# A change to a kernel

A Trainium2 kernel in Tile. Each change is traced through the code before it is run; then its result is given, and at the end why.

## The inputs

From the reference program:

~~~python
D_MODEL = 1024
BATCH = 1
SEQ = 256
DEPTH = 2
D_MIX = D_MODEL
SB_WIDTH = D_MIX // 2
CONV_WIDTH = D_MIX - SB_WIDTH
SB_HEAD_DIM = 64
SB_HEADS = SB_WIDTH // SB_HEAD_DIM
CONV_K = 3
Q_BLOCK = 128
D_FF = 7 * D_MODEL // 2
N_EXPERTS = 8
TOP_K = 2
D_PLE = 256
N_DENSE = (DEPTH + 1) // 2
N_MOE = DEPTH // 2
D_IN_PROJ = 3 * SB_WIDTH + 3 * CONV_WIDTH
EPS = 1e-6
kernel_name = "hybrid_stickbreak_shortconv_moe_ple"
_drawn_inputs = setup_inputs
def setup_inputs(seed: int = 0) -> dict:
    key = jax.random.key(seed)
    ks = jax.random.split(key, 24)
    def nrm(k, shape, scale):
        return jax.random.normal(k, shape, jnp.float32) * scale
    def gain(k, shape):
        return 1.0 + 0.02 * jax.random.normal(k, shape, jnp.float32)
    return {
        "x": nrm(ks[0], (BATCH, SEQ, D_MODEL), 1.0),
        "p": nrm(ks[1], (DEPTH, BATCH, SEQ, D_PLE), 1.0),
        "mix_norm_g": gain(ks[2], (DEPTH, D_MODEL)),
        "w_in": nrm(ks[3], (DEPTH, D_MODEL, D_IN_PROJ), D_MODEL ** -0.5),
        "q_norm_g": gain(ks[4], (DEPTH, SB_HEAD_DIM)),
        "k_norm_g": gain(ks[5], (DEPTH, SB_HEAD_DIM)),
        "conv_w": nrm(ks[6], (DEPTH, CONV_K, CONV_WIDTH), CONV_K ** -0.5),
        "conv_b": nrm(ks[7], (DEPTH, CONV_WIDTH), 0.02),
        "attn_out_g": gain(ks[8], (DEPTH, SB_WIDTH)),
        "conv_out_g": gain(ks[9], (DEPTH, CONV_WIDTH)),
        "w_o": nrm(ks[10], (DEPTH, D_MIX, D_MODEL), D_MIX ** -0.5),
        "ffn_norm_g": gain(ks[11], (DEPTH, D_MODEL)),
        "dense_w1": nrm(ks[12], (N_DENSE, D_MODEL, D_FF), D_MODEL ** -0.5),
        "dense_w3": nrm(ks[13], (N_DENSE, D_MODEL, D_FF), D_MODEL ** -0.5),
        "dense_w2": nrm(ks[14], (N_DENSE, D_FF, D_MODEL), D_FF ** -0.5),
        "router_w": nrm(ks[15], (N_MOE, D_MODEL, N_EXPERTS), D_MODEL ** -0.5),
        "moe_w1": nrm(ks[16], (N_MOE, N_EXPERTS, D_MODEL, D_FF), D_MODEL ** -0.5),
        "moe_w3": nrm(ks[17], (N_MOE, N_EXPERTS, D_MODEL, D_FF), D_MODEL ** -0.5),
        "moe_w2": nrm(ks[18], (N_MOE, N_EXPERTS, D_FF, D_MODEL), D_FF ** -0.5),
        "ple_norm_g": gain(ks[19], (DEPTH, D_MODEL)),
        "ple_gate_w": nrm(ks[20], (DEPTH, D_MODEL, D_MODEL), D_MODEL ** -0.5),
        "ple_proj_w": nrm(ks[21], (DEPTH, D_PLE, D_MODEL), D_PLE ** -0.5),
    }
def setup_inputs(seed=0):
    import zlib
    import numpy as np
    out = dict(_drawn_inputs(seed))
    spreads = {}
    factors = {'q_norm_g': 3.925,
     'k_norm_g': 7.594,
     'attn_out_g': 2.98,
     'conv_out_g': 2.71,
     'ple_norm_g': 29.512,
     'ffn_norm_g': 3.111}
    for name, (base, spread) in spreads.items():
        noise = np.random.default_rng([zlib.crc32(name.encode()), seed]).standard_normal(out[name].shape)
        drawn = base * np.exp(spread * noise) if base else spread * noise
        out[name] = __import__('jax').numpy.asarray(drawn.astype(out[name].dtype))
    for name, factor in factors.items():
        out[name] = (out[name] * factor).astype(out[name].dtype)
    return out
~~~

## The kernel

This version passes the check below. Parts that the changes do not touch are left out, as marked.

~~~python
from contextlib import ExitStack
import concourse.bass as bass
import concourse.tile as tile
from concourse import mybir
from concourse._compat import with_exitstack
F32 = mybir.dt.float32
BF16 = mybir.dt.bfloat16
F32R = mybir.dt.float32r
I32 = mybir.dt.int32
AF = mybir.ActivationFunctionType
ALU = mybir.AluOpType
AX = mybir.AxisListType
PSUM = bass.MemoryType.PSUM
P = 128
D = 1024
S = 256
NT = S // P
KD = D // P
NE = 8
NH = 8
DH = 64
NB = 7
PART = 1024
NPART = 5
LOADS = 13
EMB = 2
SPB = 2
EPS = 1e-6
G_MIX, G_FFN, G_PLE = 0, 16, 32
G_ATT, G_CONV = 48, 56
C_W, C_B = 64, 88
G_Q, G_K = 96, 98
ROUTER = 100
NPAR = 164
C_ID, C_LT, C_IOTA, C_E = 0, 128, 256, 384
NCONST = 448
@with_exitstack
def trunk(ctx: ExitStack, tc: tile.TileContext, a, out):
    nc = tc.nc
    pool = lambda name, bufs=1, **k: ctx.enter_context(tc.tile_pool(name=name, bufs=bufs, **k))
    const = pool("const")
    state = pool("state")
    rawp = pool("rawp", 14)
    wp = pool("wp", NPART)
    xp = pool("xp", 1)
    small = pool("small", 2)
    junkp = pool("junkp", 1)
    acc = pool("acc", 4, space=PSUM)
    mm = pool("mm", 2, space=PSUM)
    tp = pool("tp", 2, space=PSUM)
    tc.keep_in_program_order(nc.scalar.preload_act_table_set("natural_log_exp_and_others"))
    par = const.tile([P, NPAR], F32, name="par")
    nc.sync.dma_start(par, a["par"])
    cst = const.tile([P, NCONST], F32, name="cst")
# ... lines 55 to 58 left out
    mhalf = const.tile([P, 8], F32, name="mhalf")
    nc.vector.memset(mhalf, -0.5)
    gtr = const.tile([P, P], F32R, name="gtr")
    onesr = const.tile([P, P], F32R, name="onesr")
    one1 = const.tile([P, 1], F32, name="one1")
    nc.vector.memset(one1, 1.0)
    gqk = const.tile([P, 2], F32, name="gqk")
    nc.vector.scalar_tensor_tensor(gqk, par[:, G_Q:G_Q + 2], 0.125, par[:, G_K:G_K + 2],
                                   op0=ALU.mult, op1=ALU.mult)
    h = [state.tile([P, D], F32, name=f"h{t}") for t in range(NT)]
    def load(src, w=2048, n=1):
        raw = rawp.tile([P, w], F32, tag="raw", name="raw")
        for i in range(n):
            cs = slice(i * w // n, (i + 1) * w // n)
            nc.sync.dma_start(raw[:, cs], src[:, cs])
        return raw
    def split(raw, w=PART, pieces=1, eng=nc.vector):
        wh = wp.tile([P, w], F32R, tag="wh", name="wh")
        wl = wp.tile([P, w], F32R, tag="wl", name="wl")
        n = w // pieces
        for i in range(pieces):
            cs = slice(i * n, (i + 1) * n)
            nc.scalar.copy(wh[:, cs], raw[:, cs])
            eng.tensor_sub(wl[:, cs], raw[:, cs], wh[:, cs].bitcast(F32))
        return wh, wl
    def emb(l):
        return [(a["pT"][l].rearrange("p k s -> p (k s)"), S), (a["w_p"][l], D)]
    plan = []
    for l in range(2):
# ... lines 88 to 98 left out
    for i, x in enumerate(plan):
        if isinstance(x, list):
            flat += x[:4] + late
            late = x[4:]
            if i + 1 == len(plan) or not isinstance(plan[i + 1], list):
                flat += late
                late = []
        else:
            flat.append(x)
    plan = flat
    parts = [(x, c) for x in plan for c in range(-(-x[0].shape[-1] // PART))]
    ready = []
    raws = {}
    used = [0]
    pieces = [2]
    ahead = [NPART]
    def loads(upto):
        for i in range(len(ready), min(upto, len(parts))):
            (src, n), c = parts[i]
            if i not in raws:
                w = src.shape[-1]
                raw = load(src, w, 2 if i < 4 else 1)
                for j in range(-(-w // PART)):
                    raws[i + j] = raw[:, j * PART:min(w, (j + 1) * PART)]
    def prepare(upto, eng=nc.vector):
        loads(upto)
        while len(ready) < min(upto, len(parts)):
            i = len(ready)
            n = parts[i][0][1]
            raw = raws.pop(i)
            ready.append([x.rearrange("p (k n) -> p k n", n=n) for x in split(raw, raw.shape[-1], pieces[0], eng)])
    def weights(src=None, n=None, once=False, keep=0):
        if src is not None:
            width = src.shape[-1]
            raw = load(src, width)
            pw = min(width, PART)
            p = [[x.rearrange("p (k n) -> p k n", n=n) for x in split(raw[:, c:c + pw], pw)]
                 for c in range(0, width, pw)]
        else:
            (src, n), _ = parts[used[0]]
            i0, m = used[0], -(-src.shape[-1] // PART)
            used[0] += m
# ... lines 141 to 145 left out
        def at(k):
            c = k // kp
            if once and c not in seen:
                seen.add(c)
                if c:
                    prepare(i0 + c + ahead[0])
            return [x[:, k % kp, :] for x in p[c]]
        return at
    def mm3(ps, lh, ll, rh, rl, start, stop):
        nc.tensor.matmul(ps, ll, rh, start=start, stop=False)
        nc.tensor.matmul(ps, lh, rl, start=False, stop=False)
        nc.tensor.matmul(ps, lh, rh, start=False, stop=stop)
    def rstd(dst, ss, n):
        ms = small.tile(list(ss.shape), F32, tag="ms", name="ms")
        nc.vector.tensor_scalar(ms, ss, 1.0 / n, EPS, op0=ALU.mult, op1=ALU.add)
        nc.gpsimd.tensor_tensor(dst, ms, mhalf[:, 0:ss.shape[-1]], op=ALU.pow)
    class TokenRstd:
        def __init__(self, src=None):
            self.src = src or h
            self.ss = small.tile([P, 2, NT], F32, tag="ss", name="ss")
            self.r = None
        def part(self, n):
            for t in range(NT):
                junk = junkp.tile([P, 512], BF16, tag="junk", name="junk")
                nc.scalar.activation(junk, self.src[t][:, n * 512:(n + 1) * 512], AF.Square,
                                     accum_out=self.ss[:, n, t:t + 1])
        def done(self):
            nc.vector.tensor_add(self.ss[:, 0, :], self.ss[:, 0, :], self.ss[:, 1, :])
            self.r = small.tile([P, NT], F32, tag="r", name="r")
            rstd(self.r, self.ss[:, 0, :], D)
    def scaled_split(dh, dl, src, g):
        nc.scalar.activation(dh, src, AF.Identity, scale=g)
        nc.vector.scalar_tensor_tensor(dl, src, g, dh.bitcast(F32), op0=ALU.mult, op1=ALU.subtract)
    def x_tiles(raw=False):
        return [rawp.tile([P, KD, S], F32R, tag="raw", name=n) if raw else xp.tile([P, KD, S], F32R, tag=n, name=n)
                for n in ("xh", "xl")]
    class Transposed:
        def __init__(self, g0, other=(mm, "mm"), raw=False, src=None):
            self.g0, self.other, self.src = g0, other, src or h
            self.h, self.l = x_tiles(raw)
            self.rs = TokenRstd(self.src)
        def step(self, k):
            pts = []
            for kk, (pl, tag) in enumerate(((tp, "t"), self.other)):
                pts.append(pl.tile([P, 512], F32, tag=tag, name="pt"))
                for t in range(NT):
                    nc.tensor.transpose(pts[kk][:, t * P:(t + 1) * P],
                                        self.src[t][:, (k + kk) * P:(k + kk + 1) * P], ident)
            for kk in range(2):
                scaled_split(self.h[:, k + kk, :], self.l[:, k + kk, :], pts[kk][:, 0:S],
                             par[:, self.g0 + k + kk:self.g0 + k + kk + 1])
        def rest(self):
            self.step(4)
            self.step(6)
            if ahead[0] < NPART:
                ahead[0] = NPART
                prepare(used[0] - 2 + NPART)
            self.rs.part(0)
            self.rs.part(1)
            self.rs.done()
    def run(chunks, between=()):
        between = dict(between)
        for i, c in enumerate(chunks):
            c()
            for f in between.get(i, ()):
                f()
    def gemm_tokens(xh, xl, k0s, pss, done, srcs=None, first=False, final=False):
        chunks = []
        held = {}
        def chunk(i, t, ks=range(4)):
            if t == 0 and 0 in ks:
                held[i] = weights(*((srcs[i], 512) if srcs is not None else ()))
            if i == 0 and t == 0 and 0 in ks:
                held["ps"] = pss()
            ts = slice(t * P, (t + 1) * P)
            for k in ks:
                kk = k0s[i] + k
                mm3(held["ps"][t], xh[:, kk, ts], xl[:, kk, ts], *held[i](k),
                    start=(i == 0 and k == 0), stop=(i == len(k0s) - 1 and k == 3))
            if i == len(k0s) - 1 and 3 in ks:
                done(t, held["ps"][t])
        def halves(i, t):
            if i == 0:
                held["c"] = [held["ps"][t], *pss(1)]
            for c in range(2):
                cs = slice(c * S, (c + 1) * S)
                ps = held["c"][c][:, 0:S]
                for k in range(4):
                    kk = k0s[i] + k
                    mm3(ps, xh[:, kk, t * P:(t + 1) * P], xl[:, kk, t * P:(t + 1) * P], *[x[:, cs] for x in held[i](k)],
                        start=(i == 0 and k == 0), stop=(i == len(k0s) - 1 and k == 3))
                if i == len(k0s) - 1:
                    done(t, [ps, ps], (c,))
        def both(i):
            for k in range(4):
                for t in range(NT):
                    chunk(i, t, (k,))
        for i in range(len(k0s)):
            if i == 0 and first:
                chunks += [lambda: both(0), lambda: None]
                continue
            for t in range(NT):
                f = halves if final and t == NT - 1 else chunk
                chunks.append(lambda i=i, t=t, f=f: f(i, t))
        return chunks
    def banks(name, pl=acc, tag="acc"):
        return lambda n=NT: [pl.tile([P, 512], F32, tag=tag, name=name) for _ in range(n)]
    def mixer(l, xt, after):
        with tc.tile_pool(name="att", bufs=2) as ap, tc.tile_pool(name="att1", bufs=1) as a1:
            if l == 0:
                xh, xl = x_tiles()
                rs = TokenRstd()
                xsq = rawp.tile([P, KD, S], F32, tag="raw", name="xsq")
                raw = rawp.tile([P, 4, 512], F32, tag="raw", name="raw")
                xr = rawp.tile([P, KD, S], F32, tag="raw", name="xr")
                ready.extend([wp.tile([P, 2, 512], F32R, tag=n, name=n) for n in ("wh", "wl")] for _ in range(2))
# ... lines 262 to 266 left out
                for k in range(KD):
                    scaled_split(xh[:, k, :], xl[:, k, :], xr[:, k, :], par[:, G_MIX + k:G_MIX + k + 1])
                    if k < 4:
                        wh, wl = [x[:, k % 2, :] for x in ready[k // 2]]
                        nc.scalar.copy(wh, raw[:, k, :])
                        nc.vector.tensor_sub(wl, raw[:, k, :], wh.bitcast(F32))
                    nc.gpsimd.tensor_mul(xsq[:, k, :], xr[:, k, :], xr[:, k, :])
# ... lines 274 to 278 left out
            qk = rawp.tile([P, 2, 4, S], F32, tag="raw", name="qk")
            qT, kT = qk[:, 0], qk[:, 1]
            vg = {}
            def v_g():
                if not vg:
                    t = rawp.tile([P, 2, 1024], F32, tag="raw", name="vg")
                    vg["v"] = t[:, 0].rearrange("p (t d) -> p t d", t=NT)
                    vg["g"] = t[:, 1].rearrange("p (c s) -> p c s", c=4)
                return vg["v"], vg["g"]
            qn = rawp.tile([P, 2 * NT, 512], F32, tag="raw", name="qn")
            def tokens_in():
                pq = tp.tile([P, 512], F32, tag="t", name="pq")
                for t in range(NT):
                    nc.tensor.matmul(pq[:, t:t + 1], xsq[:, 0, t * P:(t + 1) * P], one1, start=True, stop=True)
                rs.r = small.tile([P, NT], F32, tag="r", name="r")
                rstd(rs.r, pq[:, 0:NT], D)
                nc.sync.dma_start(cst, a["cst"])
            def consts():
                gt = rawp.tile([P, P], F32, tag="raw", name="gt")
                nc.sync.dma_start(gt, a["gt"])
                nc.gpsimd.tensor_copy(gtr, gt)
                nc.gpsimd.tensor_copy(onesr, one1.broadcast_to([P, P]))
            def load_h():
                for t in range(NT):
                    nc.sync.dma_start(h[t], a["x"][t])
            def qkv_done(j):
                def done(t, ps):
# ... lines 306 to 311 left out
                    s8 = small.tile([P, NH], F32, tag="s8", name="s8")
                    nc.vector.reduce_sum(s8, n.rearrange("p (a d) -> p a d", d=DH), axis=AX.X)
                    r8 = small.tile([P, NH], F32, tag="r8", name="r8")
# ... lines 315 to 320 left out
            def head_T(j, t):
                def go():
                    pt = tp.tile([P, 512], F32, tag="t", name="pt")
                    n = qn[:, j * NT + t, :]
                    for c in range(4):
                        nc.tensor.transpose(pt[:, c * P:(c + 1) * P], n[:, c * P:(c + 1) * P], ident)
                    pv = pt.rearrange("p (c q) -> p c q", q=P)
                    if j == 0:
                        nc.vector.tensor_copy(qT[:, :, t * P:(t + 1) * P], pv)
                    else:
                        nc.scalar.activation(kT[:, :, t * P:(t + 1) * P], pv, AF.Identity, scale=gqk[:, l:l + 1])
                return go
            rbc = a1.tile([P, S], F32, tag="rbc", name="rbc")
            r2bc = a1.tile([P, S], F32, tag="r2bc", name="r2bc")
            def spread():
                rb = a1.tile([P, NT, P], F32, tag="bs", name="rb")
                prb = tp.tile([P, 512], F32, tag="t", name="prb")
                for t in range(NT):
                    nc.vector.tensor_scalar(rb[:, t, :], onesr.bitcast(F32), rs.r[:, t:t + 1], None, op0=ALU.mult)
                    nc.tensor.matmul(prb[:, t * P:(t + 1) * P], rb[:, t, :], ident, start=True, stop=True)
                nc.scalar.copy(rbc, prb[:, 0:S])
                nc.scalar.activation(r2bc, prb[:, 0:S], AF.Square)
            mh, ml = x_tiles(True)
            sqs = [a1.tile([P, S], F32, tag=f"sqs{i}", name="sqs") for i in range(2)]
            def mixed(i, k, src):
                gcol = (G_ATT, G_CONV)[i] + l * 4 + k
                scaled_split(mh[:, i * 4 + k, :], ml[:, i * 4 + k, :], src, par[:, gcol:gcol + 1])
                if k == 0:
                    nc.scalar.activation(sqs[i], src, AF.Square)
                else:
                    sq = ap.tile([P, S], F32, tag="sqk", name="sqk", bufs=1)
                    nc.scalar.activation(sq, src, AF.Square)
                    nc.gpsimd.tensor_add(sqs[i], sqs[i], sq)
            mask = lt.rearrange("p (o q) -> p o q", o=1).broadcast_to([P, 2, P])
            hd = {}
            def scores(i):
                hp, hs = i // 2, slice(i % 2 * DH, (i % 2 + 1) * DH)
                z = acc.tile([P, 512], F32, tag="acc", name="z")
                nc.tensor.matmul(z[:, 0:S], kT[hs, hp, 0:P], qT[hs, hp, :], start=True, stop=True)
                nc.tensor.matmul(z[:, S:S + P], kT[hs, hp, P:S], qT[hs, hp, P:S], start=True, stop=True)
                zz = z[:, 0:384]
                tt = ap.tile([P, 384], F32, tag="tt", name="tt", bufs=6)
# ... lines 363 to 365 left out
                sp = ap.tile([P, 3, P], F32, tag="sp", name="sp", bufs=SPB)
# ... lines 367 to 369 left out
                sph = ap.tile([P, 3, P], F32R, tag="sph", name="sph")
                nc.scalar.copy(sph, sp)
                spl = ap.tile([P, 3, P], F32R, tag="spl", name="spl")
                nc.gpsimd.tensor_sub(spl, sp, sph.bitcast(F32))
                nc.vector.scalar_tensor_tensor(tt, zz, 0.0, tt, op0=ALU.min, op1=ALU.subtract)
                hd[i] = (sph, spl, tt)
            def weigh(i):
                sph, spl, lb = hd[i]
                later = acc.tile([P, 512], F32, tag="acc", name="later")
                for n, x in enumerate((spl, sph)):
                    nc.tensor.matmul(later[:, 0:384], gtr, x.rearrange("p c q -> p (c q)"),
                                     start=(n == 0), stop=False)
                for n, x in enumerate((spl, sph)):
                    nc.tensor.matmul(later[:, P:S], onesr, x[:, 2, :], start=False, stop=(n == 1))
                nc.vector.tensor_sub(lb, lb, later[:, 0:384])
                nc.scalar.activation(lb, lb, AF.Exp)
# ... lines 386 to 388 left out
            def values(i):
                hp, hs = i // 2, slice(i % 2 * DH, (i % 2 + 1) * DH)
                w = hd.pop(i)
                v = vg["v"]
                if i % 2 == 0:
                    hd["po"] = tp.tile([P, 512], F32, tag="t", name="po")
                po = hd["po"]
                hc = slice(i * DH, (i + 1) * DH)
                nc.tensor.matmul(po[hs, 0:S], v[:, 0, hc], w.rearrange("p c q -> p (c q)")[:, 0:S],
                                 start=True, stop=False)
                nc.tensor.matmul(po[hs, P:S], v[:, 1, hc], w[:, 2, :], start=False, stop=True)
                if i % 2 == 1:
                    mixed(0, hp, po[:, 0:S])
            held = {}
            def conv_chunk(j, c):
                if c % 2 == 0:
                    held["w"] = weights()
                ps = mm.tile([P, 512], F32, tag="mm", name="pu")
                ms = slice(c % 2 * P, (c % 2 + 1) * P)
                for k in range(KD):
                    wh, wl = held["w"](k)
# ... lines 410 to 416 left out
                else:
                    bs = a1.tile([P, S], F32, tag="bs", name="bs")
                    nc.vector.tensor_mul(bs, ps[:, 0:S], rbc)
                    cv = ap.tile([P, S], F32, tag="cv", name="cv")
# ... lines 421 to 432 left out
            for j in range(3):
                cs = gemm_tokens(xh, xl, (0, 4), banks("pj"), qkv_done(j), first=(l == 0 and j == 0))
                chunks += cs
            for j in range(3):
                for c in range(4):
# ... lines 438 to 459 left out
            def part_rstd(i):
                pss_ = tp.tile([P, 512], F32, tag="t", name="pss")
                for t in range(NT):
                    nc.tensor.matmul(pss_[:, t:t + 1], sqs[i][:, t * P:(t + 1) * P], one1,
                                     start=True, stop=True)
                rm[i] = small.tile([P, NT], F32, tag=f"rm{i}", name="rm")
                rstd(rm[i], pss_[:, 0:NT], 512)
                while wait:
                    wait.pop(0)()
            def out_done(i, n):
                def done(t, ps):
                    def add():
                        hn = h[t][:, n * 512:(n + 1) * 512]
                        nc.vector.scalar_tensor_tensor(hn, ps, rm[i][:, t:t + 1], hn, op0=ALU.mult, op1=ALU.add)
                    if rm[i] is None:
                        wait.append(add)
                    else:
                        add()
                return done
            part = lambda i, n: gemm_tokens(mh, ml, (i * 4,), banks("po"), out_done(i, n))
            (c0, c1), (c2, c3), (c4, c5), (c6, c7) = part(0, 0), part(0, 1), part(1, 0), part(1, 1)
            c0(); c1()
            part_rstd(0)
# ... lines 483 to 489 left out
            c7()
            return nxt
    def hidden_T(m, fp):
        pt = tp.tile([P, 512], F32, tag="t", name="pt")
        for c in range(4):
            nc.tensor.transpose(pt[:, c * P:(c + 1) * P], m[:, c * P:(c + 1) * P], ident)
        th = fp.tile([P, 4, P], F32R, tag="th", name="th")
        tl = fp.tile([P, 4, P], F32R, tag="tl", name="tl")
        pv = pt.rearrange("p (c q) -> p c q", q=P)
        nc.scalar.copy(th, pv)
        nc.vector.tensor_sub(tl, pv, th.bitcast(F32))
        return th, tl
    def dense(l, xt, fill, nxt):
        with tc.tile_pool(name="ffn", bufs=4) as fp:
            xh, xl = xt.h, xt.l
            accs = [[None] * 2 for _ in range(NT)]
            def down_part(b, hf, hts, w, n, t):
                if accs[t][n] is None:
                    accs[t][n] = acc.tile([P, 512], F32, tag="acc", name="y")
                th, tl = hts[t]
                for c in range(2):
                    mm3(accs[t][n], th[:, hf * 2 + c, :], tl[:, hf * 2 + c, :],
                        *[x[:, n * 512:(n + 1) * 512] for x in w(c)],
                        start=(b == 0 and hf == 0 and c == 0),
                        stop=(b == NB - 1 and hf == 1 and c == 1))
            def down(b, hf, hts):
                w = weights()
                for n in range(2):
                    for t in range(NT):
                        down_part(b, hf, hts, w, n, t)
            prev = None
            for b in range(NB):
                ss = {}
                ms = {}
                def gate_done(t, ps):
                    ss[t] = fp.tile([P, 512], F32, tag="s", name="s", bufs=2)
                    nc.scalar.activation(ss[t], ps, AF.Silu, scale=xt.rs.r[:, t:t + 1])
                def up_done(t, ps):
                    ms[t] = fp.tile([P, 512], F32, tag="m", name="m", bufs=2)
                    nc.vector.scalar_tensor_tensor(ms[t], ps, xt.rs.r[:, t:t + 1], ss[t],
                                                   op0=ALU.mult, op1=ALU.mult)
# ... lines 531 to 542 left out
                hts = [hidden_T(ms[0], fp)]
                down(b - 1, 1, prev)
                if b == NB - 1:
                    fill[0]()
                hts.append(hidden_T(ms[1], fp))
                prev = hts
            for f in fill[1:]:
                f()
            w = [weights(), weights()]
            x = None
            for n in range(2):
                for t in range(NT):
                    for hf in range(2):
                        down_part(NB - 1, hf, prev, w[hf], n, t)
                    if n == 1:
                        if x is None:
                            x = nxt()
                        x.step(t * 2)
                for t in range(NT):
                    hn = h[t][:, n * 512:(n + 1) * 512]
                    nc.vector.tensor_add(hn, hn, accs[t][n])
            return x
    class Parts:
        def __init__(self):
            self.hh = rawp.tile([P, NT, D], F32R, tag="raw", name="hh")
            self.hl = rawp.tile([P, NT, D], F32R, tag="raw", name="hl")
        def part(self, n, t):
            cs = slice(n * 512, (n + 1) * 512)
            nc.scalar.copy(self.hh[:, t, cs], h[t][:, cs])
            nc.vector.tensor_sub(self.hl[:, t, cs], h[t][:, cs], self.hh[:, t, cs].bitcast(F32))
    class Route:
        def __init__(self, l):
            self.l = l
            self.rs = TokenRstd()
            self.split = Parts()
            self.hT = xp.tile([P, KD, S], F32, tag="xh", name="hT")
            self.lg = [mm.tile([P, 512], F32, tag="mm", name="plg") for _ in range(NT)]
            self.rg = const.tile([P, KD, NE], F32, tag="rg", name="rg")
            nc.vector.tensor_mul(self.rg, par[:, ROUTER:ROUTER + 64].rearrange("p (k e) -> p k e", e=NE),
                                 par[:, G_FFN + l * 8:G_FFN + l * 8 + 8]
                                 .rearrange("p (k o) -> p k o", o=1).broadcast_to([P, KD, NE]))
            self.bits = const.tile([P, 2, P], BF16, tag="bits", name="bits")
            nc.vector.tensor_copy(self.bits[:, 0, :], lt)
            nc.vector.tensor_copy(self.bits[:, 1, :], onesr.bitcast(F32))
        def half(self, n, t):
            pt = tp.tile([P, 4, P], F32, tag="t", name="pt")
            for k in range(4):
                nc.tensor.transpose(pt[:, k, :], h[t][:, (n * 4 + k) * P:(n * 4 + k + 1) * P], ident)
            ts = slice(t * P, (t + 1) * P)
            if t == 0:
                nc.scalar.copy(self.hT[:, n * 4:n * 4 + 4, ts], pt)
            else:
                nc.vector.tensor_copy(self.hT[:, n * 4:n * 4 + 4, ts], pt)
        def step(self, k):
            self.half(0, k // 2)
        def logits(self, n, t):
            for k in range(n * 4, n * 4 + 4):
                nc.tensor.matmul(self.lg[t][:, 0:NE], self.hT[:, k, t * P:(t + 1) * P], self.rg[:, k, :],
                                 start=(k == 0), stop=(k == KD - 1))
        def choose(self, mp, rp):
            self.mp, self.rp = mp, rp
            sh4 = [P, NT, NE, NE]
            lg = rp.tile([P, NT, NE], F32, tag="lg", name="lg")
            nc.scalar.copy(lg[:, 0, :], self.lg[0][:, 0:NE])
            nc.vector.tensor_copy(lg[:, 1, :], self.lg[1][:, 0:NE])
            own = lg.rearrange("p t (e o) -> p t e o", o=1).broadcast_to(sh4)
            oth = lg.rearrange("p t (o f) -> p t o f", o=1).broadcast_to(sh4)
            big = rp.tile(sh4, F32, tag="big", name="big")
            eq = rp.tile(sh4, F32, tag="eq", name="eq")
            nc.vector.tensor_tensor(eq, oth, own, op=ALU.is_equal)
            nc.vector.tensor_tensor(big, oth, own, op=ALU.is_gt)
            eqf = eq.rearrange("p t e f -> p t (e f)")
            nc.vector.tensor_mul(eqf, eqf, cst[:, C_E:C_E + 64].rearrange("p (o x) -> p o x", o=1)
                                 .broadcast_to([P, NT, 64]))
            nc.vector.tensor_add(big, big, eq)
            rank = rp.tile([P, NT, NE], F32, tag="rank", name="rank")
            nc.vector.reduce_sum(rank, big, axis=AX.X)
            sel = mp.tile([P, NT, NE], F32, tag="sel", name="sel")
            selb = rp.tile([P, NT, NE], BF16, tag="selb", name="selb")
            nc.vector.tensor_single_scalar(selb, rank, 1.5, op=ALU.is_lt)
            nc.vector.tensor_single_scalar(sel, rank, 1.5, op=ALU.is_lt)
            pp = tp.tile([P, 512], F32, tag="t", name="ppos")
            ltb, oneb = self.bits[:, 0, :], self.bits[:, 1, :]
            nc.tensor.matmul(pp[:, 0:8], ltb, selb[:, 0, :], start=True, stop=True)
            nc.tensor.matmul(pp[:, 8:16], ltb, selb[:, 1, :], start=True, stop=False)
            nc.tensor.matmul(pp[:, 8:16], oneb, selb[:, 0, :], start=False, stop=True)
            nc.tensor.matmul(pp[:, 16:24], oneb, selb[:, 0, :], start=True, stop=False)
            nc.tensor.matmul(pp[:, 16:24], oneb, selb[:, 1, :], start=False, stop=True)
            pos = mp.tile([P, NT, NE], F32, tag="pos", name="pos")
            nc.vector.tensor_copy(pos.rearrange("p t e -> p (t e)"), pp[:, 0:16])
            self.sel, self.pos, self.lgs, self.cnts = sel, pos, lg, pp
        def counts(self):
            cmax = self.rp.tile([P, 1], F32, tag="cmax", name="cmax")
            nc.vector.reduce_max(cmax, self.cnts[:, 16:24], axis=AX.X)
            self.cnt = self.mp.tile([P, 1], I32, tag="cnt", name="cnt")
            nc.vector.tensor_copy(self.cnt, cmax)
        def gates(self):
            mp, rp, r, lg = self.mp, self.rp, self.rs.r, self.lgs
            bc = lambda c: c.rearrange("p (t o) -> p t o", o=1).broadcast_to([P, NT, NE])
            self.r = mp.tile([P, NT], F32, tag="rk", name="rk")
            nc.vector.tensor_copy(self.r, r)
            nc.vector.tensor_mul(lg, lg, bc(r))
            top = rp.tile([P, NT], F32, tag="top", name="top")
            nc.vector.reduce_max(top, lg, axis=AX.X)
            gate = mp.tile([P, NT, NE], F32, tag="gate", name="gate")
            nc.vector.tensor_sub(gate, lg, bc(top))
            nc.scalar.activation(gate, gate, AF.Exp)
            nc.vector.tensor_mul(gate, gate, self.sel)
            den = rp.tile([P, NT], F32, tag="den", name="den")
            nc.vector.reduce_sum(den, gate, axis=AX.X)
            nc.vector.reciprocal(den, den)
            nc.vector.tensor_mul(gate, gate, bc(den))
            self.gate = gate
    class Gather:
        def __init__(self, rt, pos, es, mp, parts, raw):
            self.rt, self.n, self.mp, self.parts = rt, len(es), mp, parts
            self.sl = mp.tile([P, NT, self.n, P], F32R, tag="sl", name="sl")
            for t in range(NT):
                for i, e in enumerate(es):
                    nc.vector.tensor_scalar(self.sl[:, t, i, :], iota, pos[:, t, e], rt.sel[:, t, e],
                                            op0=ALU.is_equal, op1=ALU.mult)
            self.h, self.l = x_tiles(raw)
        def step(self, k, pl=tp, tag="t", apart=False):
            w = self.n * P
            pts = []
            for kk in range(2):
                if apart or not pts:
                    pt = pl.tile([P, 512], F32, tag=tag, name="pg")
                pts.append(pt[:, 0:w] if apart else pt[:, kk * S:kk * S + w])
                i = 0
                for t in range(NT):
                    for src in (self.parts.hl, self.parts.hh):
                        nc.tensor.matmul(pts[kk], src[:, t, (k + kk) * P:(k + kk + 1) * P],
                                         self.sl[:, t, :, :].rearrange("p i s -> p (i s)"),
                                         start=(i == 0), stop=(i == 2 * NT - 1))
                        i += 1
            for kk in range(2):
                gc = G_FFN + self.rt.l * 8 + k + kk
                scaled_split(self.h[:, k + kk, 0:w], self.l[:, k + kk, 0:w], pts[kk],
                             par[:, gc:gc + 1])
        def slots(self, i):
            pt = tp.tile([P, 512], F32, tag="t", name="psl")
            sl = [self.sl[:, t, i, :].bitcast(F32) for t in range(NT)]
            for t in range(NT):
                nc.tensor.transpose(pt[:, t * P:(t + 1) * P], sl[t], ident)
            for t in range(NT):
                nc.tensor.matmul(pt[:, S:S + 1], sl[t], self.rt.r[:, t:t + 1], start=(t == 0), stop=(t == NT - 1))
            slT = self.mp.tile([P, S], F32R, tag="slT", name="slT")
            rk = self.mp.tile([P, 1], F32, tag="rslot", name="rslot")
            nc.scalar.copy(rk, pt[:, S:S + 1])
            nc.scalar.copy(slT, pt[:, 0:S])
            return slT, rk
    def expert_up(ws, b, g, i, rk, fp):
        ts = slice(i * P, (i + 1) * P)
        st = {}
        def chunk(j, hf):
            if hf == 0:
                st[j] = mm.tile([P, 512], F32, tag="mm", name="pe")
            w = weights(ws[j](b, hf), 512) if ws else weights(once=True)
            for k in range(4):
                kk = hf * 4 + k
                mm3(st[j], g.h[:, kk, ts], g.l[:, kk, ts], *w(k),
                    start=(kk == 0), stop=(kk == KD - 1))
            if hf == 1:
                if j == 0:
                    st["s"] = fp.tile([P, 512], F32, tag="s", name="s")
                    nc.scalar.activation(st["s"], st[0], AF.Silu, scale=rk())
                else:
                    st["m"] = fp.tile([P, 512], F32, tag="m", name="m")
                    nc.vector.scalar_tensor_tensor(st["m"], st[1], rk(), st["s"], op0=ALU.mult, op1=ALU.mult)
        return [lambda j=j, hf=hf: chunk(j, hf) for j in range(2) for hf in range(2)], st
    def expert_down(w2, b, ht, ys):
        st = []
        def chunk(hf):
            if hf == 0:
                st.extend(ht())
            if b == 0 and hf == 0:
                ys.extend(acc.tile([P, 512], F32, tag="acc", name="y") for _ in range(2))
            th, tl = st
            w = weights(w2(b, hf), D) if w2 else weights(once=True)
            for c in range(2):
                for n in range(2):
                    mm3(ys[n], th[:, hf * 2 + c, :], tl[:, hf * 2 + c, :],
                        *[x[:, n * 512:(n + 1) * 512] for x in w(c)],
                        start=(b == 0 and hf == 0 and c == 0), stop=(b == NB - 1 and hf == 1 and c == 1))
        return [lambda: chunk(0), lambda: chunk(1)]
    def y_split(ys, y, n):
        if not y:
            t = rawp.tile([P, 2, D], F32R, tag="raw", name="y")
            y.extend((t[:, 0], t[:, 1]))
        ns = slice(n * 512, (n + 1) * 512)
        nc.scalar.copy(y[0][:, ns], ys[n])
        nc.vector.tensor_sub(y[1][:, ns], ys[n], y[0][:, ns].bitcast(F32))
    def combine(hin, hout, y, slT, gcol, n, pl=tp, tag="t", late=None):
        ns = slice(n * 512, (n + 1) * 512)
        for t in range(NT):
            pc = pl.tile([P, 512], F32, tag=tag, name="pc")
            nc.tensor.matmul(pc, slT[:, t * P:(t + 1) * P], y[1][:, ns], start=True, stop=False)
            nc.tensor.matmul(pc, slT[:, t * P:(t + 1) * P], y[0][:, ns], start=False, stop=True)
            add = (lambda t=t, pc=pc: nc.vector.scalar_tensor_tensor(
                hout[t][:, ns], pc, gcol(t), hin[t][:, ns], op0=ALU.mult, op1=ALU.add))
            if late is None:
                add()
            else:
                late.append(add)
    class Moe:
        def __init__(self, rt, m1, mp):
            self.rt, self.m1, self.mp, self.out = rt, m1, mp, None
        def pair(self, p, parts):
            return Gather(self.rt, self.rt.pos, [slice(e, e + 1) for e in (2 * p, 2 * p + 1)], self.mp,
                          parts, p % 2 == 1)
        def route(self):
            mp, rt = self.mp, self.rt
            n = len(ready)
            rt.logits(0, 0)
            rt.logits(0, 1)
            rt.rs.part(0)
            prepare(n + 1)
            rt.half(1, 0)
            rt.half(1, 1)
            rt.logits(1, 0)
            rt.logits(1, 1)
            rt.split.part(1, 0)
            rt.split.part(1, 1)
            rt.choose(self.m1, self.m1)
            g = self.pair(0, rt.split)
            rt.counts()
            rt.rs.part(1)
            rt.rs.done()
            prepare(n + 2)
            for i, k in enumerate(range(0, KD, 2)):
                g.step(k, *((acc, "acc") if i % 2 else (tp, "t")), apart=True)
            rt.gates()
            return g
        def main(self, first, fill):
            mp, rt = self.mp, self.rt
            col = lambda e: slice(e, e + 1)
            g = {0: first}
            sT = {}
            ys = {e: [] for e in range(NE)}
            yp = {e: [] for e in range(NE)}
            ht = None
            split = None
            def back(e, n, **where):
                if self.out is None:
                    t = rawp.tile([P, NT, D], F32, tag="raw", name="hout")
                    self.out = [t[:, 0], t[:, 1]]
                combine(self.out if e else h, self.out, yp[e], sT[e][0], lambda t: rt.gate[:, t, col(e)], n, **where)
            for e in range(NE):
                for b in range(NB):
                    up, st = expert_up(None, b, g[e // 2], e % 2, lambda: sT[e][1], mp)
                    pe_, pb = (e, b - 1) if b else (e - 1, NB - 1)
                    dn = expert_down(None, pb, lambda: ht, ys[pe_]) if pe_ >= 0 else ()
                    up[0]()
                    more = e % 2 == 1 and e < NE - 1
                    if more and b == 2:
                        split = Parts()
                        split.part(0, 0)
                        split.part(0, 1)
                    if (e, b) == (0, 1):
                        ht = hidden_T(ht, mp)
                    if b == 0:
                        sT[e] = g[e // 2].slots(e % 2)
                    up[1]()
                    if b == 1 and e:
                        back(e - 1, 0)
                    up[2]()
                    if b == 1 and e:
                        back(e - 1, 1)
                    up[3]()
                    if more:
                        if b == 2:
                            split.part(1, 0)
                            split.part(1, 1)
                            g[e // 2 + 1] = self.pair(e // 2 + 1, split)
                        if 3 <= b < 7:
                            g[e // 2 + 1].step((b - 3) * 2)
                    if dn:
                        dn[0]()
                    ht = hidden_T(st["m"], mp) if dn else st["m"]
                    if dn:
                        dn[1]()
                        if (e, b) == (NE - 1, EMB):
                            for f in fill:
                                f()
                        if pb == NB - 1:
                            y_split(ys[pe_], yp[pe_], 0)
                            y_split(ys[pe_], yp[pe_], 1)
            e = NE - 1
            ahead[0] = 1
            def down(w, hf, n):
                for c in range(2):
                    mm3(ys[e][n], ht[0][:, hf * 2 + c, :], ht[1][:, hf * 2 + c, :],
                        *[x[:, n * 512:(n + 1) * 512] for x in w(c)], start=False, stop=(hf == 1 and c == 1))
            w = weights()
            down(w, 0, 0)
            down(w, 0, 1)
            w = weights()
            prepare(used[0] + 1)
# ... lines 842 to 847 left out
            back(e, 1, pl=acc, tag="acc", late=late)
            return late
        def over(self):
            rt, mp = self.rt, self.mp
            pos2 = self.m1.tile([P, NT, NE], F32, tag="pos2", name="pos2")
            nc.vector.tensor_single_scalar(pos2, rt.pos, float(-P), op=ALU.add)
            split = Parts()
            for n in range(2):
                for t in range(NT):
                    split.part(n, t)
            with tc.For_i(0, NE, 1) as e:
                ce = bass.ds(e, 1)
                g = Gather(rt, pos2, [ce], mp, split, False)
                for k in range(0, KD, 2):
                    g.step(k)
# ... lines 863 to 873 left out
    def embedding(srcs=None):
        st = {}
        def go(t, n):
            if not st:
                st["pp"] = rawp.tile([P, NT, D], F32, tag="raw", name="pp")
                st["p"], st["w"] = [weights(*x) for x in srcs] if srcs else (weights(), weights(keep=1))
            ts = slice(t * P, (t + 1) * P)
            ns = slice(n * 512, (n + 1) * 512)
            ps = mm.tile([P, 512], F32, tag="mm", name="ppp")
            for k in range(2):
                mm3(ps, *[x[:, ts] for x in st["p"](k)], *[x[:, ns] for x in st["w"](k)],
                    start=(k == 0), stop=(k == 1))
            nc.scalar.copy(st["pp"][:, t, ns], ps)
        return [lambda t=t, n=n: go(t, n) for t in range(NT) for n in range(2)], lambda: st["pp"]
    def gated_embedding(l, pp, xt, p2, nxt=None, src=None):
        def done(n):
            def f(t, ps, part=range(2)):
                for c in part:
                    cs = slice(n * 512 + c * S, n * 512 + (c + 1) * S)
                    sg = p2.tile([P, S], F32, tag="sm"[c], name="sg")
                    src_ = ps[c] if isinstance(ps, list) else ps[:, c * S:(c + 1) * S]
                    nc.scalar.activation(sg, src_, AF.Sigmoid, scale=xt.rs.r[:, t:t + 1])
                    nc.vector.tensor_mul(sg, sg, pp()[:, t, cs])
                    if l == 0:
                        nc.vector.tensor_add(h[t][:, cs], h[t][:, cs], sg)
                    else:
                        nc.vector.tensor_add(sg, sg, xt.src[t][:, cs])
                        nc.sync.dma_start(out[t][:, cs], sg)
            return f
        c = []
        for n in range(2):
            c += gemm_tokens(xt.h, xt.l, (0, 4), banks("pgate"), done(n),
                             None if src is None else [src[n, 0], src[n, 1]], final=(l == 1 and n == 1))
        between = {0: [xt.rest]}
        res = {}
        if nxt is not None:
            def make():
                res["x"] = nxt()
                res["x"].step(0)
            between[6] = [make, lambda: res["x"].step(2)]
        run(c, between)
        return res.get("x")
    with tc.manual_schedule(engines={mybir.EngineType.PE}):
        ffn = mixer(0, None, lambda: Transposed(G_FFN, (acc, "acc")))
        prep, pp = embedding()
        xt = dense(0, ffn, prep, lambda: Transposed(G_PLE, raw=True))
        with tc.tile_pool(name="ple2", bufs=2) as p2:
            mix = gated_embedding(0, pp, xt, p2, lambda: Transposed(G_MIX + 8))
        rt = mixer(1, mix, lambda: Route(1))
        rt.split.part(0, 0)
        rt.split.part(0, 1)
        with tc.tile_pool(name="moe1", bufs=1) as m1, tc.tile_pool(name="moe2", bufs=2) as mp:
            prep, pp = embedding()
            moe = Moe(rt, m1, mp)
            pieces[0] = 1
            def last(pp, src=None, late=()):
                xt = Transposed(G_PLE + 8, src=moe.out)
                xt.step(0)
                xt.step(2)
                for f in late:
                    f()
                gated_embedding(1, pp, xt, mp, None, src)
            with tc.manual_schedule(engines={mybir.EngineType.Activation, mybir.EngineType.DVE}):
                loads(len(ready) + 2 * LOADS)
                late = moe.main(moe.route(), prep)
                ahead[0] = 3
# ... lines 940 to 946 left out
def _layout(inp):
# ... lines 948 to 950 left out
    def rows(w, kb, nb):
        lead = w.shape[:-2]
        k, n = w.shape[-2:]
        w = w.reshape(*lead, k // (kb * P), kb, P, n // nb, nb)
        i = len(lead)
        w = w.transpose(*range(i), i + 3, i, i + 2, i + 1, i + 4)
        return c(w.reshape(*lead, n // nb, k // (kb * P), P, kb * nb))
    def down(w):
        lead = w.shape[:-2]
        w = w.reshape(*lead, NB, 2, 2, P, D)
        i = len(lead)
        return c(w.transpose(*range(i), i, i + 1, i + 3, i + 2, i + 4).reshape(*lead, NB, 2, P, 2 * D))
    w_in = np.empty((2, 6, 2, P, 2048), np.float32)
    w_in[:, 0:3] = rows(f["w_in"][:, :, 0:1536], 4, 512)
# ... lines 965 to 983 left out
    cst[:, C_E:C_E + 64] = (e[None, :] < e[:, None]).reshape(1, 64)
    return {
        "x": c(f["x"].reshape(NT, P, D)),
        "xT": c(f["x"].reshape(S, KD, P).transpose(2, 1, 0)),
# ... lines 988 to 1002 left out
def kernel(**inputs):
# ... lines 1004 to 1008 left out
    aps = {n: nc.dram_tensor(n, v.shape, mybir.dt.from_np(v.dtype), kind="ExternalInput").ap()
           for n, v in arrays.items()}
    out = nc.dram_tensor("out", (NT, P, D), F32, kind="ExternalOutput").ap()
    with tile.TileContext(nc) as tc:
        trunk(tc, aps, out)
    r = run_bass_kernel_spmd(nc, [arrays], core_ids=[0])
    return r.results[0]["out"].reshape(1, S, D)
~~~

## The check

Each version is built for the chip and then run in the instruction-level simulator with its race detector on. The run must end, and the outputs must be finite and agree with the reference within bounds. A version can fail by a data race, a semaphore race, a deadlock, NaN or inf, wrong values, a read of memory that it has not written, or a refusal by the build. The simulator fills memory that was never written with NaN and refuses most reads of bytes that still belong to an earlier tile. Tile gives a tile its slot at its first write; tiles of one tag take their slots in the order in which the code first writes them, while other ready work may be reordered; a deadlock over slots is found when the kernel is built. The race detector takes semaphore waits and drains, with what follows from them, as order. Queue order serves between TensorE's matmuls and transposes, except in the row-tile case below; on another engine it does not order a compute instruction's write after an earlier compute instruction's read, whatever the distance. It also counts as data races, when nothing orders them, two engines on one PSUM bank and 32-partition quadrant, reads included; two matmuls from different row tiles of one tiling mode into one bank and quadrant; and two Pool instructions in which different Q7 cores both read or both write the same 16 partitions, the cores being counted from each operand's start partition. A wait on an engine's compute instruction covers its earlier compute instructions. Most reads of SBUF or PSUM bytes last written under another tensor's name are refused, padding included.

## Change 1, to the kernel above

~~~diff
--- before.py
+++ after.py
@@ -22,8 +22,9 @@
 NB = 7
 PART = 1024
 NPART = 5
-LOADS = 13
+LOADS = 9
 EMB = 2
+MORE = 14
 SPB = 2
 EPS = 1e-6
 G_MIX, G_FFN, G_PLE = 0, 16, 32
@@ -564,17 +565,25 @@
             return x
     class Parts:
         def __init__(self):
-            self.hh = rawp.tile([P, NT, D], F32R, tag="raw", name="hh")
-            self.hl = rawp.tile([P, NT, D], F32R, tag="raw", name="hl")
+            self.x = {}
+        def half(self, n):
+            if n not in self.x:
+                self.x[n] = rawp.tile([P, 2, NT, 512], F32R, tag="raw", name="hx")
         def part(self, n, t):
-            cs = slice(n * 512, (n + 1) * 512)
-            nc.scalar.copy(self.hh[:, t, cs], h[t][:, cs])
-            nc.vector.tensor_sub(self.hl[:, t, cs], h[t][:, cs], self.hh[:, t, cs].bitcast(F32))
+            self.half(n)
+            hh, hl = self.x[n][:, 0, t, :], self.x[n][:, 1, t, :]
+            hn = h[t][:, n * 512:(n + 1) * 512]
+            nc.scalar.copy(hh, hn)
+            nc.vector.tensor_sub(hl, hn, hh.bitcast(F32))
+        def block(self, k, t):
+            return [self.x[k // 4][:, i, t, k % 4 * P:(k % 4 + 1) * P] for i in (1, 0)]
     class Route:
         def __init__(self, l):
             self.l = l
             self.rs = TokenRstd()
             self.split = Parts()
+            self.split.half(0)
+            self.split.half(1)
             self.hT = xp.tile([P, KD, S], F32, tag="xh", name="hT")
             self.lg = [mm.tile([P, 512], F32, tag="mm", name="plg") for _ in range(NT)]
             self.rg = const.tile([P, KD, NE], F32, tag="rg", name="rg")
@@ -671,8 +680,8 @@
                 pts.append(pt[:, 0:w] if apart else pt[:, kk * S:kk * S + w])
                 i = 0
                 for t in range(NT):
-                    for src in (self.parts.hl, self.parts.hh):
-                        nc.tensor.matmul(pts[kk], src[:, t, (k + kk) * P:(k + kk + 1) * P],
+                    for src in self.parts.block(k + kk, t):
+                        nc.tensor.matmul(pts[kk], src,
                                          self.sl[:, t, :, :].rearrange("p i s -> p (i s)"),
                                          start=(i == 0), stop=(i == 2 * NT - 1))
                         i += 1
@@ -764,6 +773,7 @@
             rt.logits(1, 1)
             rt.split.part(1, 0)
             rt.split.part(1, 1)
+            loads(n + 2 * MORE)
             rt.choose(self.m1, self.m1)
             g = self.pair(0, rt.split)
             rt.counts()
@@ -799,6 +809,9 @@
                         split = Parts()
                         split.part(0, 0)
                         split.part(0, 1)
+                    if more and b == 5:
+                        split.part(1, 0)
+                        split.part(1, 1)
                     if (e, b) == (0, 1):
                         ht = hidden_T(ht, mp)
                     if b == 0:
@@ -812,8 +825,6 @@
                     up[3]()
                     if more:
                         if b == 2:
-                            split.part(1, 0)
-                            split.part(1, 1)
                             g[e // 2 + 1] = self.pair(e // 2 + 1, split)
                         if 3 <= b < 7:
                             g[e // 2 + 1].step((b - 3) * 2)
~~~

### Trace

1. The hunks, in order.
- Constants: `LOADS` 13 to 9, new `MORE = 14`; both set how far weight loads run ahead in tag "raw" of `rawp` (14 slots).
- `Parts`: tiles `hh`, `hl` of [P, NT, D] become two tiles "hx" of [P, 2, NT, 512] F32R, one per column half, tag "raw"; new `half`, `block`.
- `Route.__init__`: calls `half(0)`, `half(1)`, which are tile() calls only.
- `Gather.step`: the stationary operand comes from `parts.block`.
- `Moe.route`: new `loads(n + 2 * MORE)` after `rt.split.part(1, 1)`.
- `Moe.main`: `split.part(1, 0)`, `split.part(1, 1)` move from b == 2 (after `up[3]`) to b == 5 (after `up[0]`).

2. Size and operands. One hx is 2 x 2 x 512 x 4 = 8192 bytes a partition, equal to the old `hh` (2 x 1024 x 4) and to `raw` (2048 x 4). The pool does not grow. `nc.scalar.copy` writes an F32R SBUF slice [P, 512]; `tensor_sub` has two SBUF inputs, both from partition 0. The matmul operand is [P, 128], unit step, F32R like `sl`. All are legal forms for their engines.

3. Indices of `block`. `part(n, t)` writes `x[n][:, 0, t, :]` (high) and `x[n][:, 1, t, :]` (low) from `h[t][:, n*512:(n+1)*512]`. For k = 0: x[0], columns 0:128. For k = 3: x[0], 384:512. For k = 5: x[1], 128:256, which is h columns 640:768 = 5 x 128 onward. For k = 7: x[1], 384:512. `k % 4 * P` parses as `(k % 4) * P`. The order `(1, 0)` gives low then high, so i still runs 0 to 3 with start on 0 and stop on 3. The mapping matches.

4. Is each half written before it is read?
- Route: `rt.split.part(0, 0)`, `part(0, 1)` follow `mixer`; `part(1, *)` stand in `route` before the four `g.step` calls.
- Main, e in 1, 3, 5: `step((b - 3) * 2)` gives k = 0 at b = 3 (blocks 0, 1), k = 2 at b = 4 (blocks 2, 3), both in x[0], written at b = 2. At b = 5, k = 4 reads x[1]; `part(1, *)` run after `up[0]()` of that trip, the step after `up[3]()`. The key 1 exists by then, and `split` is the object given to `self.pair` at b = 2.
- `over`: all four parts precede the loop.
- Does `h` change between b = 2 and b = 5? `back` calls `combine(self.out if e else h, self.out, ...)`, which writes only `self.out`. `h` is constant through `main`.

5. Slot count at the first `loads`. Let n = len(ready) on entry. A load of 2048 columns covers two parts, so `loads(n + 2 * LOADS)` asks for about LOADS slots, fewer those already in `raws`. Old code: `hh` and `hl` were both written by `part(0, *)`, so 2 + 13 = 15 against 14 slots. `prepare(n + 1)` in `route` splits part n, and if that is the second half of a raw already loaded, that slot frees without `g.step`. The parity of n depends on the plan and `weights`, which are left out and are not guessed at. The passing code shows that with 13 loads and two held tiles enough frees, since no later ACT or DVE instruction before `g.step` needs a new raw slot: `pair(0)` has raw False.

6. The new hazard. hx1 is now first written at `part(1, 0)`, after the loads in code order, on ACT under `manual_schedule`. If all slots were taken, ACT would block before `prepare(n + 2)`. Count: hx0 (1) + at most 9 raws for parts n to n+17, 10 if misaligned, + hx1 = at most 12 of 14. Mixer tiles still held (`mh`, `ml`, `qk`, `vg`, `qn`) have their readers earlier in program order than `route`, so they free independently. hx1 gets its slot; `LOADS = 9` closes this.

7. Second `loads(n + 28)`. `n = len(ready)` in `route` is the same n, as `loads` does not append to `ready`. It adds 5 raws: parts n to n+27 span 14 raws, or 15 if misaligned. With hx0 and hx1 that is 16 or 17 requests, so two or three DMAs wait on the sync queue. What frees them? Aligned: `prepare(n + 1)` and `prepare(n + 2)` finish raw 0; misaligned, `prepare(n + 1)` finishes it. `g.step` k = 0, 2 release hx0, k = 4, 6 release hx1. These need `sl`, `xh`/`xl` (pool `xp`), and tp/acc banks, none from "raw", and no DMA lies between in `choose`, `counts`, `rs.done` or `gates`. `prepare(n + 2)` needs its raw (an early load) and wp slots, unchanged. The waiting DMAs proceed at the latest after the gather.

8. Steady state in `main`. `prepare(upto)` calls `loads(upto)`, which skips indices in `raws`; new loads resume only when upto passes n + 28, against n + 26 before. A raw load is written in code one `prepare` before its split, so few weight raws are live once the lead is consumed. The first other raw tile is y or `hout`, at e = 1 (y_split at b = 0). Expert 0 consumes 7 x (4 + 2) raws less one down pair, about 40, far beyond the 14 of lead. The lead is gone before then.

9. e odd, b = 2 to 6. Live raw tiles, old: `hout`, hh, hl, gathered xh/xl for an odd pair (2), and weight raws. New: hx0 from b = 2 to b = 4, hx1 from b = 5 to b = 6. Live count is lower at every point. At e = 7 `more` is false. The embedding tile `pp` at (7, EMB) is untouched.

10. Neighbours and waits of the moved instructions. At b = 5, the ACT copy and DVE subtract sit after the splits emitted by `up[0]`, and before those of `up[1]`. They need `h` and one raw slot; the slot comes from a raw whose split is earlier in ACT and DVE order, or from hx0, whose last PE readers are at b = 4. No wait points forward. The copy to subtract dependency, PE reads of hx and slot reuse are tile accesses for which Tile emits semaphores; high and low slices are disjoint within the tile. No PSUM access moves and no explicit wait is removed.

11. Weighing. Indices, write-before-read and values close in steps 3 and 4. The riskiest new access is the first write of hx1 at `rt.split.part(1, 0)`, behind the weight loads in tag "raw"; `LOADS = 9` leaves it a slot, and `loads(n + 2 * MORE)` stands after `part(1, 1)`, so its overflow waits only on `prepare` and `g.step`. The residual risk is a slot deadlock at build, tied to the plan in lines left out. The forecast is a pass.

Verdict before the run: it passes the check (chance of passing: 82 in 100).

### Result

The version passed the check.

## Why change 1 passed

A near version deadlocked:

~~~text
DeadlockException: Deadlock detected!
Tile hx_4700 (needed by I-4839, InstTensorCopy from kernel.py::575) is waiting for a slot of tag 'raw' of pool 'rawp' (bufs=14); all of that tag's slots are held by hx_4699, raw_4777, raw_4779, raw_4781, raw_4783, raw_4785, raw_4787, raw_4789, raw_4791, raw_4793, raw_4795, raw_4797, raw_4799, raw_4801.
If the tiles on a line above must be live at the same time, raise bufs= for their tag or give some of them another tag.
  line 1021, in kernel: with tile.TileContext(nc) as tc:
~~~

From that version to this one:

~~~diff
--- before.py
+++ after.py
@@ -23,6 +23,7 @@
 PART = 1024
 NPART = 5
-LOADS = 13
+LOADS = 9
 EMB = 2
+MORE = 14
 SPB = 2
 EPS = 1e-6
@@ -773,4 +774,5 @@
             rt.split.part(1, 0)
             rt.split.part(1, 1)
+            loads(n + 2 * MORE)
             rt.choose(self.m1, self.m1)
             g = self.pair(0, rt.split)
@@ -808,4 +810,7 @@
                         split.part(0, 0)
                         split.part(0, 1)
+                    if more and b == 5:
+                        split.part(1, 0)
+                        split.part(1, 1)
                     if (e, b) == (0, 1):
                         ht = hidden_T(ht, mp)
@@ -820,7 +825,4 @@
                     up[3]()
                     if more:
-                        if b == 5:
-                            split.part(1, 0)
-                            split.part(1, 1)
                         if b == 2:
                             g[e // 2 + 1] = self.pair(e // 2 + 1, split)
~~~

The place most open to failure was the first write of the second "hx" tile, at `rt.split.part(1, 0)` in `route`. The rule comes from the check and the code: a tile gets its slot at its first write, and tiles of one tag are first written in code order. `loads(len(ready) + 2 * LOADS)` stands before `route`, so its "raw" tiles take slots ahead of the second hx.

The near version had `LOADS = 13`. Its message lists hx_4699 and 13 raw tiles, raw_4777 to raw_4801, as holding all 14 slots while hx_4700 waits. Their consecutive numbers fit `Route.__init__`, which calls `half(0)` and `half(1)` back to back, so hx_4699 is half 0 and hx_4700 is half 1. Half 0 is released only by `g.step`, and the `prepare(n + 2)` split follows the blocked write in the fixed ACT/DVE order, so nothing frees a slot.

The original kernel also had `LOADS = 13`. There `part(0, *)` wrote both `hh` and `hl` before the loads, so both held slots and only a DMA waited.

`LOADS = 9` gives about 1 + 9 + 1 = 11 of 14, and 12 at most. `loads(n + 2 * MORE)` follows `rt.split.part(1, 1)`, so its excess loads wait only on `prepare` and `g.step`, which need no new "raw" slot. Either line without the other is not run.

On a chip. No chip run of this version is shown, and a pass in the simulator leaves that open.

The trace in hindsight. Step 6 decided it: it placed hx1's first write behind the loads and counted at most 12 of 14 slots, closed by `LOADS = 9`. The near version's message confirms that hazard with 1 + 13 = 14 held.

Step 8 is false at "A raw load is written in code one `prepare` before its split": `prepare` calls `loads(upto)` and then splits up to the same `upto`, so a load that is not already in `raws` stands in the same `prepare` as the split of its first part. Its conclusion, that few weight raws are live once the lead is consumed, does not need that sentence. Step 9 holds for the range it names, odd e with `more` true and b = 2 to 6: the old `hh`, `hl` (2) face one hx tile at most.

Steps 5, 7 and 8 rested on the left-out plan and `weights`. The pass settles the slot deadlock doubt of step 11 for this build.

To carry over. When a change delays the first write of a tile to after a burst of prefetch loads in the same tag, count the slots held at that write against `bufs`. Check that whatever frees a slot does not stand behind the write in a fixed engine order.
